# A change to a kernel

A Trainium2 kernel in raw Bass. Each change is traced through the code before it is run; then its result is given, and at the end why.

## The inputs

From the reference program:

~~~python
D_MODEL = 1024
BATCH = 1
SEQ = 256
DEPTH = 2
CHUNK = 64
EPS = 1e-6
HG_HEADS = 4
HG_DK = 128
HG_DV = 128
HG_WIDTH = HG_HEADS * HG_DV
SW_HEADS = 8
KV_HEADS = 2
GROUP = SW_HEADS // KV_HEADS
HEAD_DIM = 64
SW_WIDTH = SW_HEADS * HEAD_DIM
KV_WIDTH = KV_HEADS * HEAD_DIM
WINDOW = 128
W_CHUNKS = WINDOW // CHUNK
IN_WIDTH = 4 * HG_WIDTH + SW_WIDTH + 2 * KV_WIDTH + 2 * D_MODEL
D_FF = 3584
N_EXPERTS = 8
TOP_K = 2
N_DENSE = (DEPTH + 1) // 2
N_MOE = DEPTH // 2
PLE_DIM = 256
kernel_name = "hybrid_hgrn2_swa_moe_trunk"
_drawn_inputs = setup_inputs
def setup_inputs(seed: int = 0) -> dict:
    key = jax.random.key(seed)
    ks = jax.random.split(key, 24)
    f32 = jnp.float32
    def nrm(k, shape, fan_in):
        return jax.random.normal(k, shape, f32) * fan_in ** -0.5
    def gain(k, shape):
        return 1.0 + 0.02 * jax.random.normal(k, shape, f32)
    return {
        "x": jax.random.normal(ks[0], (BATCH, SEQ, D_MODEL), f32),
        "p": jax.random.normal(ks[1], (DEPTH, BATCH, SEQ, PLE_DIM), f32),
        "lb_logits": jax.random.normal(ks[2], (DEPTH, HG_WIDTH), f32),
        "g_mix": gain(ks[3], (DEPTH, D_MODEL)),
        "w_in": nrm(ks[4], (DEPTH, D_MODEL, IN_WIDTH), D_MODEL),
        "q_norm": gain(ks[5], (DEPTH, HEAD_DIM)),
        "k_norm": gain(ks[6], (DEPTH, HEAD_DIM)),
        "sinks": 0.5 * jax.random.normal(ks[7], (DEPTH, SW_HEADS), f32),
        "hgrn_norm": gain(ks[8], (DEPTH, HG_WIDTH)),
        "w_pa": nrm(ks[9], (DEPTH, HG_WIDTH, D_MODEL), HG_WIDTH),
        "w_pb": nrm(ks[10], (DEPTH, SW_WIDTH, D_MODEL), SW_WIDTH),
        "w_o": nrm(ks[11], (DEPTH, D_MODEL, D_MODEL), D_MODEL),
        "g_ffn": gain(ks[12], (DEPTH, D_MODEL)),
        "w_dense_gate": nrm(ks[13], (N_DENSE, D_MODEL, D_FF), D_MODEL),
        "w_dense_up": nrm(ks[14], (N_DENSE, D_MODEL, D_FF), D_MODEL),
        "w_dense_down": nrm(ks[15], (N_DENSE, D_FF, D_MODEL), D_FF),
        "w_router": nrm(ks[16], (N_MOE, D_MODEL, N_EXPERTS), D_MODEL),
        "w_moe_gate": nrm(ks[17], (N_MOE, N_EXPERTS, D_MODEL, D_FF), D_MODEL),
        "w_moe_up": nrm(ks[18], (N_MOE, N_EXPERTS, D_MODEL, D_FF), D_MODEL),
        "w_moe_down": nrm(ks[19], (N_MOE, N_EXPERTS, D_FF, D_MODEL), D_FF),
        "g_ple": gain(ks[20], (DEPTH, D_MODEL)),
        "w_ple_gate": nrm(ks[21], (DEPTH, D_MODEL, D_MODEL), D_MODEL),
        "w_ple_up": nrm(ks[22], (DEPTH, PLE_DIM, D_MODEL), PLE_DIM),
    }
def setup_inputs(seed=0):
    import zlib
    import numpy as np
    out = dict(_drawn_inputs(seed))
    spreads = {}
    factors = {'q_norm': 6.389, 'k_norm': 3.697, 'sinks': 8.0, 'g_ple': 8.0}
    for name, (base, spread) in spreads.items():
        noise = np.random.default_rng([zlib.crc32(name.encode()), seed]).standard_normal(out[name].shape)
        drawn = base * np.exp(spread * noise) if base else spread * noise
        out[name] = __import__('jax').numpy.asarray(drawn.astype(out[name].dtype))
    for name, factor in factors.items():
        out[name] = (out[name] * factor).astype(out[name].dtype)
    return out
~~~

## The kernel

This version passes the check below. Parts that the changes do not touch are left out, as marked.

~~~python
from contextlib import ExitStack
import concourse.bass as bass
from concourse import mybir
ALU = mybir.AluOpType
ACT = mybir.ActivationFunctionType
F32 = mybir.dt.float32
F32R = mybir.dt.float32r
I32 = mybir.dt.int32
U8 = mybir.dt.uint8
AX_X = mybir.AxisListType.X
P = 128
BANK = 512
EPS = 1e-6
CHUNK = 64
BLOCK = 32
HEADS = 4
SW_HEADS = 8
KV_HEADS = 2
HEAD_DIM = 64
TOP_K = 2
RAW_SLOTS = 6
SLOTS = 3
BIG = 96
SMALL = 64
UNIT = 2048
# ... lines 26 to 28 left out
def build_trunk(nc, x_in, p_in, lb_logits, g_mix, w_in, q_norm, k_norm, sinks, hgrn_norm, w_pa, w_pb, w_o,
                g_ffn, w_dense_gate, w_dense_up, w_dense_down, w_router, w_moe_gate, w_moe_up, w_moe_down,
                g_ple, w_ple_gate, w_ple_up, out):
    _, SEQ, D = x_in.shape
# ... lines 33 to 35 left out
    D_FF = w_dense_gate.shape[2]
    EXPERTS = w_moe_gate.shape[1]
    TILES = SEQ // P
    KD = D // P
    HW = HEADS * P
    SW = SW_HEADS * HEAD_DIM
    KV = KV_HEADS * HEAD_DIM
    STEPS = D_FF // BANK
    EXTRA = 6
    PAIRS = EXPERTS // 2
    TAIL = EXPERTS - 2
# ... lines 47 to 60 left out
    def in_units(layer):
        units = []
        for c0, width in IN_COLUMNS:
            per = UNIT // width
# ... lines 65 to 82 left out
    def mixer_units(gate, up, down):
        units = []
        for s in range(STEPS):
            units += column_units(gate, s) + column_units(up, s)
            if s:
                units += down_units(down, s - 1)
        return units + down_units(down, STEPS - 1)
    DENSE_UNITS = mixer_units(w_dense_gate[0], w_dense_up[0], w_dense_down[0])
    MIX0 = 0
    DENSE0 = len(MIX_UNITS[0])
    PLE0 = DENSE0 + len(DENSE_UNITS)
# ... lines 94 to 135 stand in the diff
    LEVEL_COUNT = len(LEVEL_HALF)
    FIRST_PARTS = [(0, 0, 1), (0, 1, 1), (0, 2, 1), (0, 3, 1), (1, 0, 2), (1, 2, 2)]
    FIRST_ENDS = [(0, 3), (1, 2)]
# ... lines 139 to 153 left out
    with ExitStack() as ctx:
        def sb(name, shape, dt=F32):
# ... lines 156 to 166 stand in the diff
        inner = [sb("inner_hi", [P, 4 * SEQ], F32R), sb("inner_lo", [P, 4 * SEQ], F32R)]
        innerT = [a[:, :].rearrange("p (k t) -> p k t", k=4) for a in inner]
        arena = sb("arena", [P, 4096 + 3584 + 5120 + 1536 + 1280])
        wide = arena[:, 0:4096]
        q_tok = wide[:, 0:1024].rearrange("p (t n) -> p t n", t=TILES)
# ... lines 172 to 181 stand in the diff
        silu_g = toks[:, 0:1024].rearrange("p (t n) -> p t n", t=TILES)
        i_tok = toks[:, 1024:2048].rearrange("p (t n) -> p t n", t=TILES)
# ... lines 184 to 190 stand in the diff
        big_slots = deep[:, 872:872 + 3 * ITEMS * 2].rearrange("p (g i c) -> p g i c", g=3, i=ITEMS)
        small_slots = deep[:, 964:964 + ITEMS * 2].rearrange("p (i c) -> p i c", i=ITEMS)
# ... lines 193 to 197 left out
        sw_sq = att[:, 0:TILES * (SW + KV)].rearrange("p (t n) -> p t n", t=TILES)
# ... lines 199 to 205 stand in the diff
        kbT = qk_mem[:, 1024:1280]
        pick = qk_mem[:, 768:1024].rearrange("p (t s) -> p t s", t=TILES)
        p_tok = sb("p_tok", [P, TILES, PLE])
        ident = sb("ident", [P, P])
# ... lines 210 to 212 left out
        LEVELS = [16, 8, 4, 2, 1]
# ... lines 214 to 221 stand in the diff
        q_scale = sb("q_scale", [P, DEPTH])
        lb = sb("lb", [P, DEPTH, HEADS])
        lb_rest = sb("lb_rest", [P, DEPTH, HEADS])
        lb_tmp = sb("lb_tmp", [P, 6, HEADS])
# ... lines 226 to 258 left out
        counts = sb("counts", [P, EXPERTS])
# ... lines 260 to 286 left out
        ps = ctx.enter_context(nc.psum_tensor("ps", [P, 8, BANK], F32))
        x_rows = nc.dram_tensor("x_rows", [SEQ + P, D], F32)
        x_sum = nc.dram_tensor("x_sum", [SEQ + P, D], F32)
        slot_rows = nc.dram_tensor("slot_rows", [P * ITEMS, 2], F32)
# ... lines 291 to 320 stand in the diff
        ones_written = sem("ones_written")
# ... lines 322 to 324 left out
        spot_filled = [sem(f"spot{n}_filled") for n in range(SPOTS)]
        end_filled = [sem(f"end{n}_filled") for n in range(2)]
# ... lines 327 to 332 stand in the diff
        first_low = sem("first_low")
        high_ready = sem("high_ready")
        low_ready = sem("low_ready")
        units_used = sem("units_used")
# ... lines 337 to 420 left out
        gathered = sem("gathered")
        first_hT_ready = sem("first_hT_ready")
        second_hT_ready = sem("second_hT_ready")
        silu_ready = sem("silu_ready")
        item_act_ready = sem("item_act_ready")
        item_act_turned = sem("item_act_turned")
        item_aT_ready = sem("item_aT_ready")
        tokens_ready = sem("tokens_ready")
        sum_rows_ready = sem("sum_rows_ready")
        slots_loaded = sem("slots_loaded")
# ... lines 431 to 443 left out
        ple_up_taken = sem("ple_up_taken")
# ... lines 445 to 455 left out
        def _(sp):
# ... lines 457 to 479 left out
            sp.dma_start(router[:, :, :], w_router[0].rearrange("(k p) e -> p k e", p=P)).then_inc(router_loaded, 16)
            sp.dma_start(sink_row[:, :, :], sinks.unsqueeze(0).to_broadcast([P, DEPTH, SW_HEADS])).then_inc(router_loaded, 16)
            def load_p(layer):
                sp.dma_start(p_tok[:, :, :], p_in[layer, 0].rearrange("(t p) d -> p t d", p=P)).then_inc(p_loaded, 16)
# ... lines 484 to 486 left out
            sp.wait_ge(p_transposed, 1)
            load_p(1)
            for n, source in enumerate(MIX_UNITS[1]):
                load_unit(MIX1 + n, source)
            sp.wait_ge(hgrn_out, TILES * DEPTH)
# ... lines 492 to 508 stand in the diff
            sp.wait_ge(rows_stored, 32)
            sp.dma_start(end_raw(0).rearrange("p (k n) -> p k n", n=D), PLE_UNITS[1][0]).then_inc(first_end_filled, 16)
            sp.wait_ge(routed, 1)
            later_items = sp.value_load(n_items_i[0:1, 0:1], min_val=EXPERTS - 1, max_val=EXPERTS + EXTRA - 1)
            with sp.Fori(0, later_items) as t:
# ... lines 514 to 516 left out
                for n, source in enumerate(expert_pieces(expert(w_moe_gate), expert(w_moe_up), expert(w_moe_down))):
                    if n in BEHIND:
                        sp.wait_ge(pieces_used, t * ITEM_PIECES + (ITEM_PIECES + BEHIND[n] + 1))
                    else:
                        sp.wait_ge(pieces_used, t * ITEM_PIECES + (BEHIND_BEFORE[n] + 1))
                    load_expert(n, source)
            sp.wait_ge(pieces_used, later_items * ITEM_PIECES + (DOWN0 + 1))
            for n in range(1, GATE_UNITS):
                if n == GATE_UNITS - 1:
                    sp.wait_ge(low_ready, UP1 + 2)
                sp.dma_start(end_raw(n).rearrange("p (k n) -> p k n", n=D), PLE_UNITS[1][n]).then_inc(end_filled[(n - 1) % 2], 16)
# ... lines 528 to 533 left out
        def _(pool):
# ... lines 535 to 559 left out
            def fetch_slots():
# ... lines 561 to 617 left out
                tail = pool.value_load(n_items_i[0:1, 1:2], min_val=1, max_val=EXTRA + 1)
# ... lines 619 to 642 left out
        def _(act_e):
# ... lines 644 to 658 left out
            def norm(n, gain, used):
                def high(ks):
# ... lines 661 to 786 left out
            def dense():
# ... lines 788 to 799 left out
                for part in range(2):
                    keep_up(DENSE0 + item_down(STEPS - 2) + part)
                    act_e.wait_ge(act_transposed, TILES * STEPS)
                    act_e.wait_ge(units_used, DENSE0 + item_down(STEPS - 2) + part + 1)
                    if part:
                        act_e.wait_ge(actT_ready, TILES * (STEPS - 1) + part)
                    nc.scalar.activation(last_act(innerT[0], part), last_act_ps(part), ACT.Copy).then_inc(actT_high, 1)
                keep_up(PLE0 - 1)
            def take_ple_up(t):
                act_e.wait_ge(ple_up_tiles, t + 1)
                nc.scalar.activation(ple_up[:, t, :], banks(2 * t, 2), ACT.Copy).then_inc(ple_up_taken, 1)
            def experts():
# ... lines 812 to 817 left out
                act_e.wait_ge(gathered, 2)
                nc.scalar.activation(item_hT[:, 4:8, :], banks(UP).rearrange("p (k s) -> p k s", k=4)[:, :, 0:BIG],
                                     ACT.Copy).then_inc(second_hT_ready, 1)
                take_ple_up(1)
                act_e.wait_ge(top_ready, 1)
# ... lines 823 to 834 stand in the diff
                                             ACT.Copy).then_inc(second_hT_ready, 1)
                def take_y(n_rows, at):
                    act_e.wait_ge(pieces_used, at(ITEM_PIECES, ITEM_PIECES))
                    act_e.wait_ge(sum_rows_ready, at(1, 1))
                    if n_rows == BIG:
                        for g in range(3):
                            cols = slice(g * D // 4, (g + 1) * D // 4)
                            last = nc.scalar.activation(y_rows[:, cols], big_y[g], ACT.Copy, scale=gate_now[:, g:g + 1])
                    else:
# ... lines 844 to 851 stand in the diff
                    take_y(SMALL, small)
# ... lines 853 to 862 stand in the diff
                    if n:
# ... lines 864 to 870 stand in the diff
                high_of(1)
                high_of(2)
            def end_high():
                act_e.wait_ge(end_filled[0], 32)
                act_e.wait_ge(units_used, UP1 + 1)
                nc.scalar.activation(w_hi[:, UP1 % SLOTS, :], end_raw(SLOTS), ACT.Copy).then_inc(high_ready, 1)
            def embedding(layer):
# ... lines 878 to 887 left out
                if layer == 0:
                    act_e.wait_ge(units_used, base + GATE_UNITS)
# ... lines 890 to 949 left out
        def _(dve):
# ... lines 951 to 963 left out
            def low(part, full, cols):
# ... lines 965 to 1036 left out
            def exponents(j):
# ... lines 1038 to 1049 left out
                else:
                    ev = e.rearrange("p (h c j) -> p h c j", h=HEADS, c=4)
                    bv = bT.rearrange("p (h c j) -> p h c j", h=HEADS, c=4)
                    def end(c):
# ... lines 1054 to 1320 left out
            def place_codes():
                tokens = [P, TILES, EXPERTS]
                def each(a):
# ... lines 1324 to 1350 left out
            def order_items():
                table = [P, ITEMS, EXPERTS]
                numbers = column[:, 0:ITEMS].unsqueeze(2).to_broadcast(table)
                def each(a):
# ... lines 1355 to 1366 left out
            def experts():
                route()
                gather_part(1, BIG)
                order_experts()
# ... lines 1371 to 1380 stand in the diff
                def small_rows(i):
                    nc.vector.tensor_scalar(sum_rows[:, 0:1], small_slots[:, bass.ds(i, 1), 0], 2.0, half_of[:, 0:1], ALU.mult, ALU.add)
                    nc.vector.tensor_copy(gate_now[:, 0:1], small_slots[:, bass.ds(i, 1), 1]).then_inc(sum_rows_ready, 1)
# ... lines 1384 to 1399 stand in the diff
                    def first_rows():
# ... lines 1401 to 1404 left out
                    def second_rows():
# ... lines 1406 to 1413 stand in the diff
                        dve.wait_ge(small_sums, 32 + 16 * (PAIRS - 1))
# ... lines 1415 to 1423 stand in the diff
                    link(nc.vector.tensor_copy(token_now[:, 0:1], small_slots[:, bass.ds(tail + TAIL, 1), 0]))
                    link(nc.vector.tensor_scalar(token_now[:, 1:2], token_now[:, 0:1], -float(P), None, ALU.add))
                item(SMALL, final, 0, final_rows)
                for t in range(TILES):
                    last = nc.vector.tensor_scalar(spread[t], column[:, :], token_now[:, t:t + 1], None, ALU.is_equal)
                last.then_inc(spread_ready, 1)
# ... lines 1430 to 1436 stand in the diff
                    tile, half = PIECES[piece]
                    dve.wait_ge(item_combined, SPREAD_COUNT[piece])
# ... lines 1439 to 1449 left out
            def end_low():
                dve.wait_ge(high_ready, UP1 + SLOTS + 1)
                nc.vector.tensor_tensor(w_lo[:, UP1 % SLOTS, :], end_raw(SLOTS), w_hi[:, UP1 % SLOTS, :].bitcast(F32),
                                        ALU.subtract).then_inc(low_ready, 1)
            def split_p():
                dve.wait_ge(pT_high, 1)
                low(inner, banks(P_BANK[0]), (slice(None), slice(0, PLE * TILES))).then_inc(pT_ready, 1)
            def embedding(layer):
# ... lines 1458 to 1467 left out
                for piece, (t, half) in enumerate(PIECES):
                    cols = slice(half * BANK, (half + 1) * BANK)
                    if layer:
                        dve.wait_ge(ple_gate_ready, TILES + piece + 1)
                        up = ple_up[:, t, cols]
                    else:
# ... lines 1474 to 1479 left out
                        up = banks(4 + 2 * t + half)
# ... lines 1481 to 1519 left out
        def _(pe):
            def products(o, x_parts, x_cols, n, width, k, cols, first, last):
                parts = [a[:, n % SLOTS, :].rearrange("p (k n) -> p k n", n=width)[:, k, cols] for a in (w_hi, w_lo)]
# ... lines 1523 to 1529 left out
            def piece_products(o, x_parts, x_cols, n, k, cols, first, last):
                parts = [a[:, n % SLOTS, :].rearrange("p (k n) -> p k n", n=D)[:, k, cols] for a in (w_hi, w_lo)]
# ... lines 1532 to 1534 left out
            def mm(o, lhsT, rhs, start, stop, second_in_bank=False):
                return nc.tensor.matmul(o, lhsT, rhs, start=start, stop=stop, skip_group_check=second_in_bank)
# ... lines 1537 to 1605 left out
            def first_products(k):
                whole = (0, k) in FIRST_ENDS
                outs = [banks(COLUMN_BANK[F] + t) for t in range(TILES)]
                high, low = (a[:, 0, k * BANK:(k + 1) * BANK] for a in (w_hi, w_lo))
# ... lines 1610 to 1622 left out
            def column_unit(n0, u, width, bank0, norm=None):
                per = UNIT // width
# ... lines 1625 to 1645 left out
            def level_product(layer, g):
# ... lines 1647 to 1649 left out
                if g == 0:
                    pe.wait_ge(q_taken, layer + 1)
                    left, right = kT, qT
# ... lines 1653 to 1694 left out
            def attention_out(layer, a):
# ... lines 1696 to 1698 left out
                for h in range(SW_HEADS):
                    d0 = h // 4 * HEAD_DIM
                    for n, queries in enumerate(CHUNKS):
                        if a and n == 0:
                            values = v_window[:, d0:d0 + HEAD_DIM]
                        else:
                            values = qkv[:, a, SW + KV + d0:SW + KV + d0 + HEAD_DIM]
# ... lines 1706 to 1807 left out
            def dense():
                def down_unit(s, u):
                    for kk in range(2):
                        k = 2 * u + kk
                        for t in range(TILES):
                            for half in range(2):
                                last = products(banks(2 * t + half), innerT, columns(k, t), DENSE0 + item_down(s) + u, D,
                                                kk, slice(half * BANK, (half + 1) * BANK), s == 0 and k == 0, False)
                    last.then_inc(units_used, 1)
                def flip_act(s):
                    for t in range(TILES):
                        pe.wait_ge(act_ready, TILES * s + t + 1)
                        for k in range(4):
                            last = nc.tensor.transpose(banks(6 + t)[:, k * P:(k + 1) * P], act[t][:, k * P:(k + 1) * P], ident[:, :])
                        last.then_inc(act_transposed, 1)
# ... lines 1823 to 1853 left out
            def route():
# ... lines 1855 to 1873 left out
                earlier_places, places, counts = (banks(TRA)[:, n * EXPERTS:(n + 1) * EXPERTS] for n in range(3))
# ... lines 1875 to 1885 left out
            def gather_first():
                pe.wait_ge(picks_ready, 1)
                for k in range(KD):
# ... lines 1889 to 1891 left out
                    if k % 4 == 3:
                        last.then_inc(gathered, 1)
# ... lines 1894 to 1896 left out
            def experts():
# ... lines 1898 to 1901 left out
                ple_up_tile(1, [(1, 0), (1, 1)])
# ... lines 1903 to 1986 stand in the diff
                    for half, own in enumerate(CHUNKS):
                        mm(banks(2 * t + half), spread[t][own, :], y_rows[own, 0:BANK], True, True).then_inc(item_combined, 1)
# ... lines 1989 to 2037 left out
~~~

## The check

Each version is built for the chip and then run in the instruction-level simulator with its race detector on. The run must end, and the outputs must be finite and agree with the reference within bounds. A version can fail by a data race, a semaphore race, a deadlock, NaN or inf, wrong values, a read of memory that it has not written, or a refusal by the build. The simulator fills memory that was never written with NaN and refuses most reads of bytes that still belong to an earlier tile. The race detector takes semaphore waits and drains, with what follows from them, as order. Queue order serves between TensorE's matmuls and transposes, except in the row-tile case below; on another engine it does not order a compute instruction's write after an earlier compute instruction's read, whatever the distance. It also counts as data races, when nothing orders them, two engines on one PSUM bank and 32-partition quadrant, reads included; two matmuls from different row tiles of one tiling mode into one bank and quadrant; and two Pool instructions in which different Q7 cores both read or both write the same 16 partitions, the cores being counted from each operand's start partition. A wait on an engine's compute instruction covers its earlier compute instructions. Most reads of SBUF or PSUM bytes last written under another tensor's name are refused, padding included.

## Change 1, to the kernel above

~~~diff
--- before.py
+++ after.py
@@ -94,42 +94,52 @@
     MIX1 = PLE0 + len(PLE_UNITS[0])
     UP1 = MIX1 + len(MIX_UNITS[1])
     MIX_AT = [MIX0, MIX1]
-    WIDTHS = [2 * D, D_FF - 2 * D]
-    STEP_AT = [0, WIDTHS[0]]
-    ROWS_EACH = [width // BANK for width in WIDTHS]
     QUARTERS = 4
-    GATE0, UP0, GATE1, UP_1, DOWN0, DOWN1 = 0, KD, 2 * KD, 3 * KD, 4 * KD, 4 * KD + QUARTERS
-    ITEM_PIECES = DOWN1 + QUARTERS
-    assert WIDTHS[1] == 3 * BANK and KD == 8
+    QUARTER = D_FF // QUARTERS
+    HALF = QUARTER // 2
+    ROWS_EACH = QUARTER // P
+    DOWN_ROWS = [range(0, 4), range(4, ROWS_EACH)]
+    GATE0, UP0, DOWN0 = 0, KD, 2 * KD
+    ITEM_PIECES = DOWN0 + 2 * QUARTERS
+    GROUP_BANKS = [(6, 7), (4, 5), (2, 3)]
+    assert HALF <= BANK and ROWS_EACH == 7 and KD == 2 * QUARTERS == 8
     def expert_pieces(gate, up, down):
-        def columns_of(w, s):
-            return [w[k * P:(k + 1) * P, STEP_AT[s]:STEP_AT[s] + WIDTHS[s]] for k in range(KD)]
-        def downs_of(s):
-            n = P * ROWS_EACH[s]
-            return [down[STEP_AT[s] + u * n:STEP_AT[s] + (u + 1) * n, :].rearrange("(p k) n -> p k n", k=ROWS_EACH[s])
-                    for u in range(QUARTERS)]
-        return columns_of(gate, 0) + columns_of(up, 0) + columns_of(gate, 1) + columns_of(up, 1) + downs_of(0) + downs_of(1)
-    HALF_ITEM = KD * 2
-    BEHIND_BEFORE = {GATE0: DOWN0, GATE0 + 1: DOWN0}
-    BEHIND_BEFORE.update({GATE0 + 2 + k: DOWN0 + 1 + k // 2 for k in range(6)})
-    BEHIND_BEFORE.update({UP0 + k: DOWN1 + (8 * k + 7) // 12 for k in range(6)})
-    BEHIND = {UP0 + 6: GATE0, UP0 + 7: GATE0 + 1, DOWN0: UP0 + 7}
-    BEHIND.update({GATE1 + k: GATE0 + 2 + (6 * k + 5) // 8 for k in range(KD)})
-    BEHIND.update({UP_1 + k: UP0 + (6 * k + 5) // 8 for k in range(KD)})
-    BEHIND.update({DOWN0 + 1 + u: GATE1 + (16 * u + 15) // 6 for u in range(3)})
-    BEHIND.update({DOWN1 + u: UP_1 + 2 * u + 1 for u in range(QUARTERS)})
-    ARENA_SPOT = HALF_ITEM
-    AFTER_FIRST = [0, 1, 2, 6, 3, 4, 5, 7]
-    FILLED_BY = {GATE0: (ARENA_SPOT, 0), GATE0 + 1: (ARENA_SPOT + 1, 0),
-                 UP0 + 6: (ARENA_SPOT, 1), UP0 + 7: (ARENA_SPOT + 1, 1), DOWN0: (ARENA_SPOT + 1, 2)}
-    FILLED_BY.update({GATE0 + 2 + k: (k, 0) for k in range(6)})
-    FILLED_BY.update({UP0 + k: (KD + k, 0) for k in range(6)})
-    FILLED_BY.update({GATE1 + k: (AFTER_FIRST[k], k not in (3, 7)) for k in range(KD)})
-    FILLED_BY.update({UP_1 + k: (KD + AFTER_FIRST[k], k not in (3, 7)) for k in range(KD)})
-    FILLED_BY.update({DOWN0 + 1: (2, 2), DOWN0 + 2: (4, 2), DOWN0 + 3: (5, 2)})
-    FILLED_BY.update({DOWN1: (KD + 1, 2), DOWN1 + 1: (KD + 2, 2), DOWN1 + 2: (KD + 4, 2), DOWN1 + 3: (KD + 5, 2)})
-    SPOTS = HALF_ITEM + 2
-    FILLS = [sum(by == spot for by, _ in FILLED_BY.values()) for spot in range(SPOTS)]
+        def rows_of(w):
+            return [w[k * P:(k + 1) * P, :] for k in range(KD)]
+        def downs_of(q):
+            neighbours = down[q * QUARTER:(q + 1) * QUARTER, :].rearrange("(p r) n -> p r n", r=ROWS_EACH)
+            return [neighbours[:, js[0]:js[-1] + 1, :] for js in DOWN_ROWS]
+        return rows_of(gate) + rows_of(up) + [piece for q in range(QUARTERS) for piece in downs_of(q)]
+    DOWN_SIZE = [len(DOWN_ROWS[u % 2]) * D for u in range(2 * QUARTERS)]
+    DOWN_AT = [0] + [sum(DOWN_SIZE[1:u]) for u in range(1, 2 * QUARTERS)]
+    RING = (KD - 1) * D_FF
+    assert sum(DOWN_SIZE[1:]) <= RING and max(D_FF, DOWN_SIZE[0]) <= 2 * UNIT
+    def last_down_over(end):
+        return DOWN0 + max(u for u in range(1, 2 * QUARTERS) if DOWN_AT[u] < end)
+    SPOTS = KD
+    TURNS = 3
+    BEHIND_BEFORE = {GATE0: DOWN0}
+    BEHIND_BEFORE.update({GATE0 + k: last_down_over(k * D_FF) for k in range(1, KD)})
+    BEHIND = {UP0 + k: GATE0 + k for k in range(KD)}
+    BEHIND.update({DOWN0 + u: UP0 + u for u in range(2 * QUARTERS)})
+    assert all(DOWN_AT[u] + DOWN_SIZE[u] <= u * D_FF for u in range(1, 2 * QUARTERS))
+    def each_of(counts):
+        return counts if isinstance(counts, tuple) else (counts, counts)
+    def of_pair(t, n_rows):
+        def at(counts, off):
+            big, small = each_of(counts)
+            return t * (big + small) + (off if n_rows == BIG else big + off)
+        return at
+    def of_extra(t):
+        def at(counts, off):
+            big, small = each_of(counts)
+            return t * big + ((PAIRS - 1) * (big + small) + off)
+        return at
+    FIRST_PARTS_UNDER = {1: (0, 1), 2: (0, 1, 2), 3: (0, 1, 2), 4: (2,)}
+    LAST_IN_SLOT = [UP1 - 1 - (UP1 - 1 - slot) % SLOTS for slot in range(SLOTS)]
+    FIRST_RING = sorted(((k, max(LAST_IN_SLOT[slot] for slot in under)) for k, under in FIRST_PARTS_UNDER.items()), key=lambda a: a[1])
+    BY_GROUP = (3, 2)
+    BEHIND_LAST_GROUP = (4, 2)
     def raw_at(n):
         return (n - UP1) % RAW_SLOTS
     LEVEL_HALF = [64, 32, 16, 8, 4, 2, 1, 128]
@@ -156,11 +166,15 @@
             return ctx.enter_context(nc.sbuf_tensor(name, shape, dt))
         def sem(name):
             return ctx.enter_context(nc.semaphore(name))
+        w_hi = sb("w_hi", [P, SLOTS, UNIT], F32R)
+        ring_at = nc.sbuf_base - 4 * SLOTS * UNIT
+        w_lo = sb("w_lo", [P, SLOTS, UNIT], F32R)
         raw = sb("raw", [P, RAW_SLOTS, UNIT])
-        parts_at = nc.sbuf_base
-        w_hi = sb("w_hi", [P, SLOTS, UNIT], F32R)
-        w_lo = sb("w_lo", [P, SLOTS, UNIT], F32R)
-        whole = nc.alloc_sbuf_tensor_at("whole", [P, 2, SLOTS, UNIT], F32, offset=parts_at)
+        sc_small = sb("sc_small", [P, HEADS * TILES, BLOCK])
+        sw_mask = sb("sw_mask", [P, P])
+        v_window = sb("v_window", [P, KV])
+        ring = nc.alloc_sbuf_tensor_at("ring", [P, RING], F32, offset=ring_at)
+        assert nc.sbuf_base - ring_at >= 4 * RING
         x = sb("x", [P, TILES, D])
         normed = sb("normed", [P, TILES, D])
         hT = [sb("hT_hi", [P, KD, SEQ], F32R), sb("hT_lo", [P, KD, SEQ], F32R)]
@@ -172,10 +186,10 @@
         f_tok = wide[:, 1024:2048].rearrange("p (t n) -> p t n", t=TILES)
         branch = wide.rearrange("p (t n) -> p t n", t=TILES)
         act = [wide[:, n * BANK:(n + 1) * BANK] for n in range(2)]
-        item_act = wide[:, 0:3 * BANK]
-        spread = [wide[:, 3 * BANK + t * P:3 * BANK + (t + 1) * P] for t in range(TILES)]
+        item_act = wide[:, 0:3 * QUARTER]
+        spread = [wide[:, 3 * QUARTER + t * P:3 * QUARTER + (t + 1) * P] for t in range(TILES)]
         x_gained = wide[:, 0:2048].rearrange("p (t n) -> p t n", t=TILES)
-        x_slots = wide[:, 2048:3072]
+        x_slots = x[:, 0, :]
         gain_rows = wide[:, 2048:3072]
         y_rows = wide[:, 3072:3072 + 3 * D // 4]
         toks = arena[:, 4096:7680]
@@ -184,7 +198,7 @@
         qkv = toks[:, 2048:3584].rearrange("p (t n) -> p t n", t=TILES)
         ple_gate = toks[:, 0:2048].rearrange("p (t n) -> p t n", t=TILES)
         up_weights = toks[:, 0:UNIT].rearrange("p (k n) -> p k n", n=D)
-        item_aT = [toks[:, 0:3 * BANK], toks[:, 3 * BANK:3 * BANK + 3 * WIDTHS[1] // 4]]
+        item_aT = toks[:, 0:3 * QUARTER]
         item_hT = toks[:, 2816:3584].rearrange("p (k s) -> p k s", k=KD)
         deep = arena[:, 7680:12800]
         p_whole = deep[:, 0:PLE * TILES]
@@ -199,7 +213,6 @@
         score_mem = arena[:, 12800:14336]
         sc_tile = score_mem[:, 0:1024].rearrange("p (n t) -> p n t", t=P)
         sc_second = sc_tile[:, :, CHUNK:P]
-        sc_small = sb("sc_small", [P, HEADS * TILES, BLOCK])
         sc_cross = score_mem[:, 1024:1536].rearrange("p (n t) -> p n t", t=P)
         qk_mem = arena[:, 14336:15616]
         qbT = qk_mem[:, 0:1024].rearrange("p (h t) -> p h t", h=HEADS)
@@ -214,8 +227,6 @@
         masks = sb("masks", [P, 1 + len(LEVELS), BLOCK], U8)
         int_a = toks[:, 0:P].bitcast(I32)
         int_b = toks[:, P:2 * P].bitcast(I32)
-        sw_mask = sb("sw_mask", [P, P])
-        v_window = sb("v_window", [P, KV])
         before = sb("before", [P, EXPERTS, EXPERTS])
         param_rows = sb("param_rows", [P, P])
         params = sb("params", [P, P])
@@ -291,30 +302,24 @@
         GATE, UP, TRA, TRB = 4, 5, 6, 7
         def banks(b, n=1):
             return ps[:, b:b + n, :].rearrange("p b n -> p (b n)")
-        small_mem = arena[:, 10752:10752 + 2 * UNIT]
-        raw_mem = raw[:, :, :].rearrange("p s n -> p (s n)")
-        whole_mem = whole[:, :, :, :].rearrange("p a s n -> p (a s n)")
-        def in_piece(s, of_up, k):
-            if s:
-                return (raw_mem if of_up else whole_mem)[:, k * WIDTHS[1]:(k + 1) * WIDTHS[1]]
-            if of_up:
-                return raw_mem[:, k * UNIT:(k + 1) * UNIT] if k < 6 else small_mem[:, (k - 6) * UNIT:(k - 5) * UNIT]
-            return small_mem[:, k * UNIT:(k + 1) * UNIT] if k < 2 else whole_mem[:, (k - 2) * UNIT:(k - 1) * UNIT]
-        def down_piece(s, u):
-            n = ROWS_EACH[s] * D
-            if s:
-                mem = raw_mem[:, u * n:(u + 1) * n]
-            else:
-                mem = whole_mem[:, (u - 1) * n:u * n] if u else small_mem
-            return mem.rearrange("p (k n) -> p k n", n=D)
-        expert_mem = [in_piece(s, of_up, k) for s in range(2) for of_up in (False, True) for k in range(KD)]
-        expert_mem += [down_piece(s, u) for s in range(2) for u in range(QUARTERS)]
+        arena_spot = arena[:, 10752:10752 + 2 * UNIT]
+        def in_piece(k):
+            return ring[:, (k - 1) * D_FF:k * D_FF] if k else arena_spot[:, 0:D_FF]
+        def down_piece(u):
+            mem = ring[:, DOWN_AT[u]:DOWN_AT[u] + DOWN_SIZE[u]] if u else arena_spot[:, 0:DOWN_SIZE[0]]
+            return mem.rearrange("p (r n) -> p r n", n=D)
+        expert_mem = [in_piece(k) for k in range(KD)] * 2 + [down_piece(u) for u in range(2 * QUARTERS)]
+        def group_ps(b):
+            low, high = GROUP_BANKS[b]
+            return ps[:, low:high + 1, 0:HALF]
+        def group_act(b):
+            return item_act[:, b * QUARTER:(b + 1) * QUARTER].rearrange("p (h n) -> p h n", h=2)
         first_end = normed.rearrange("p t n -> p (t n)")
         def end_raw(n):
-            return small_mem[:, (n - 1) % 2 * UNIT:((n - 1) % 2 + 1) * UNIT] if n else first_end
+            return arena_spot[:, (n - 1) % 2 * UNIT:((n - 1) % 2 + 1) * UNIT] if n else first_end
         def last_act(a, part):
             return a[:, 2 * part:2 * part + 2, :].rearrange("p k (t c) -> p k t c", t=TILES)
-        big_y = [banks(0)[:, 0:D // 4], banks(0)[:, D // 4:D // 2], banks(7)[:, 0:D // 4]]
+        big_y = [banks(0)[:, 0:D // 4], banks(0)[:, D // 4:D // 2], banks(1)[:, 0:D // 4]]
         def last_act_ps(part):
             return ps[:, 6:8, :].rearrange("p t (k c) -> p k t c", k=4)[:, 2 * part:2 * part + 2]
         x_loaded = [sem(f"x_pair{j}_loaded") for j in range(KD // 2)]
@@ -327,6 +332,7 @@
         first_end_filled = sem("first_end_filled")
         up_weights_filled = sem("up_weights_filled")
         pieces_used = sem("pieces_used")
+        groups_done = sem("groups_done")
         raw_filled = [sem(f"raw{s}_filled") for s in range(RAW_SLOTS)]
         first_filled = [sem(f"first{k}_filled") for k in range(UNIT // BANK - 1)]
         first_high = sem("first_high")
@@ -492,17 +498,16 @@
             sp.wait_ge(ya_transposed, DEPTH)
             sp.dma_start(up_weights, PLE_UNITS[1][GATE_UNITS]).then_inc(up_weights_filled, 16)
             def load_expert(n, source):
-                sp.dma_start(expert_mem[n], source).then_inc(spot_filled[FILLED_BY[n][0]], 16)
+                sp.dma_start(expert_mem[n], source).then_inc(spot_filled[n % SPOTS], 16)
             first = expert_pieces(w_moe_gate[0, 0], w_moe_up[0, 0], w_moe_down[0, 0])
             load_expert(GATE0, first[GATE0])
-            load_expert(GATE0 + 1, first[GATE0 + 1])
-            for k in range(RAW_SLOTS):
-                sp.wait_ge(low_ready, UP1 - RAW_SLOTS + k + 1)
-                load_expert(UP0 + k, first[UP0 + k])
-            sp.wait_ge(units_used, UP1)
-            for k in range(2, KD):
+            for k, freed in ((5, 3), (6, 5), (7, 6)):
+                sp.wait_ge(low_ready, UP1 - RAW_SLOTS + freed)
                 load_expert(GATE0 + k, first[GATE0 + k])
-            for n in range(UP0 + 6, ITEM_PIECES):
+            for k, unit in FIRST_RING:
+                sp.wait_ge(units_used, unit + 1)
+                load_expert(GATE0 + k, first[GATE0 + k])
+            for n in range(UP0, ITEM_PIECES):
                 sp.wait_ge(pieces_used, BEHIND[n] + 1)
                 load_expert(n, first[n])
             sp.wait_ge(gathered, 2)
@@ -823,12 +828,13 @@
                 for t in range(TILES):
                     nc.scalar.activation(gate_w[:, t, :], gate_w[:, t, :], ACT.Exp, scale=rstd[:, t:t + 1]).then_inc(route_exps, 1)
                 def item(n_rows, at, next_rows):
-                    blocks = 3 if n_rows == BIG else 2
-                    for s, gates_done in ((0, GATE0 + KD), (1, GATE1 + KD)):
-                        n = WIDTHS[s] // QUARTERS
-                        act_e.wait_ge(pieces_used, at(ITEM_PIECES, gates_done))
-                        nc.scalar.activation(item_act[:, 0:blocks * n].rearrange("p (b n) -> p b n", n=n), ps[:, GATE:GATE + blocks, 0:n],
-                                             ACT.Silu).then_inc(silu_ready, 1)
+                    groups = 3 if n_rows == BIG else 2
+                    for b in range(groups):
+                        if b < groups - 1:
+                            act_e.wait_ge(groups_done, at(BEHIND_LAST_GROUP, b + 1))
+                        else:
+                            act_e.wait_ge(pieces_used, at(ITEM_PIECES, UP0))
+                        nc.scalar.activation(group_act(b), group_ps(b), ACT.Silu).then_inc(silu_ready, 1)
                     if next_rows:
                         act_e.wait_ge(gathered, at(2, 4))
                         nc.scalar.activation(item_hT[:, 4:8, 0:next_rows], banks(UP).rearrange("p (k s) -> p k s", k=4)[:, :, 0:next_rows],
@@ -844,8 +850,7 @@
                         last = nc.scalar.activation(y_rows[:, 0:BANK], banks(0), ACT.Copy, scale=gate_now[:, 0:1])
                     last.then_inc(y_ready, 1)
                 with act_e.Fori(0, PAIRS - 1) as t:
-                    big = lambda per, off: t * (2 * per) + off
-                    small = lambda per, off: t * (2 * per) + (per + off)
+                    big, small = of_pair(t, BIG), of_pair(t, SMALL)
                     item(BIG, big, SMALL)
                     take_y(BIG, big)
                     item(SMALL, small, BIG)
@@ -853,10 +858,10 @@
                 act_e.wait_ge(routed, 1)
                 tail = act_e.value_load(n_items_i[0:1, 1:2], min_val=1, max_val=EXTRA + 1)
                 with act_e.Fori(0, tail) as t:
-                    extra = lambda per, off: t * per + (TAIL * per + off)
+                    extra = of_extra(t)
                     item(BIG, extra, BIG)
                     take_y(BIG, extra)
-                final = lambda per, off: tail * per + (TAIL * per + off)
+                final = of_extra(tail)
                 item(SMALL, final, 0)
                 def high_of(n):
                     spot = (UP1 + n) % SLOTS
@@ -864,7 +869,7 @@
                         act_e.wait_ge(end_filled[n - 1], 16)
                     else:
                         act_e.wait_ge(first_end_filled, 16)
-                    act_e.wait_ge(pieces_used, final(ITEM_PIECES, DOWN0 + 2 + spot // 2))
+                    act_e.wait_ge(pieces_used, final(ITEM_PIECES, last_down_over((spot + 1) * UNIT) + 1))
                     nc.scalar.activation(w_hi[:, spot, :], end_raw(n), ACT.Copy).then_inc(high_ready, 1)
                 high_of(0)
                 take_y(SMALL, final)
@@ -1371,10 +1376,12 @@
                 place_codes()
                 place_gates()
                 order_items()
-                def turn_out(s, at, blocks):
-                    taken = blocks * WIDTHS[s] // QUARTERS
-                    dve.wait_ge(item_act_turned, at(2, s + 1))
-                    nc.vector.tensor_copy(item_aT[s][:, 0:taken], banks(1, 3)[:, 0:taken]).then_inc(item_aT_ready, 1)
+                def turn_out(b, at):
+                    dve.wait_ge(item_act_turned, at(BY_GROUP, b + 1))
+                    low, high = GROUP_BANKS[b]
+                    cut = b * QUARTER + BANK
+                    nc.vector.tensor_copy(item_aT[:, b * QUARTER:cut], banks(low))
+                    nc.vector.tensor_copy(item_aT[:, cut:(b + 1) * QUARTER], banks(high)[:, 0:QUARTER - BANK]).then_inc(item_aT_ready, 1)
                 def big_rows(i):
                     nc.vector.tensor_scalar(sum_rows[:, :], big_slots[:, :, bass.ds(i, 1), 0], 4.0, quarter[:, 0:1], ALU.mult, ALU.add)
                     nc.vector.tensor_copy(gate_now[:, :], big_slots[:, :, bass.ds(i, 1), 1]).then_inc(sum_rows_ready, 1)
@@ -1384,16 +1391,17 @@
                 def next_tokens(i):
                     nc.vector.tensor_copy(slot_token[:, :], slots[:, bass.ds(i, 1), 0]).then_inc(tokens_ready, 1)
                 def item(n_rows, at, next_rows, bookkeeping):
-                    blocks = 3 if n_rows == BIG else 2
-                    for s, ups_done in ((0, UP0 + KD), (1, UP_1 + KD)):
-                        n = WIDTHS[s] // QUARTERS
-                        acts = item_act[:, 0:blocks * n].rearrange("p (b n) -> p b n", n=n)
-                        dve.wait_ge(pieces_used, at(ITEM_PIECES, ups_done))
-                        dve.wait_ge(silu_ready, at(2, s + 1))
-                        nc.vector.tensor_tensor(acts, acts, ps[:, 1:1 + blocks, 0:n], ALU.mult).then_inc(item_act_ready, 1)
-                        turn_out(s, at, blocks)
-                        if s == 0:
-                            bookkeeping()
+                    groups = 3 if n_rows == BIG else 2
+                    bookkeeping()
+                    for b in range(groups):
+                        if b < groups - 1:
+                            dve.wait_ge(groups_done, at(BEHIND_LAST_GROUP, groups + b))
+                        else:
+                            dve.wait_ge(pieces_used, at(ITEM_PIECES, DOWN0))
+                        dve.wait_ge(silu_ready, at(BY_GROUP, b + 1))
+                        nc.vector.tensor_tensor(group_act(b), group_act(b), group_ps(b), ALU.mult).then_inc(item_act_ready, 1)
+                    for b in range(groups):
+                        turn_out(b, at)
                     if next_rows:
                         gather_part(at(2, 3), next_rows)
                 with dve.Fori(0, PAIRS - 1) as t:
@@ -1406,8 +1414,8 @@
                         dve.wait_ge(big_sums, t * 48 + 48)
                         small_rows(t * 2 + 1)
                         next_tokens(t * 2 + 2)
-                    item(BIG, lambda per, off: t * (2 * per) + off, SMALL, first_rows)
-                    item(SMALL, lambda per, off: t * (2 * per) + (per + off), BIG, second_rows)
+                    item(BIG, of_pair(t, BIG), SMALL, first_rows)
+                    item(SMALL, of_pair(t, SMALL), BIG, second_rows)
                 tail = dve.value_load(n_items_i[0:1, 1:2], min_val=1, max_val=EXTRA + 1)
                 with dve.Fori(0, tail) as t:
                     def extra_rows():
@@ -1415,9 +1423,8 @@
                         dve.wait_ge(big_sums, t * 48 + 48 * (PAIRS - 1))
                         big_rows(t + TAIL)
                         next_tokens(t + (TAIL + 1))
-                    item(BIG, lambda per, off: t * per + (TAIL * per + off), BIG, extra_rows)
-                def final(per, off):
-                    return tail * per + (TAIL * per + off)
+                    item(BIG, of_extra(t), BIG, extra_rows)
+                final = of_extra(tail)
                 def final_rows():
                     dve.wait_ge(big_sums, tail * 48 + 48 * (PAIRS - 1))
                     small_rows(tail + TAIL)
@@ -1430,7 +1437,7 @@
                 def low_of(n):
                     dve.wait_ge(high_ready, UP1 + n + 1)
                     spot = (UP1 + n) % SLOTS
-                    dve.wait_ge(pieces_used, final(ITEM_PIECES, DOWN0 + 3 + (spot + 1) // 2))
+                    dve.wait_ge(pieces_used, final(ITEM_PIECES, last_down_over((SLOTS + spot + 1) * UNIT) + 1))
                     nc.vector.tensor_tensor(w_lo[:, spot, :], end_raw(n), w_hi[:, spot, :].bitcast(F32), ALU.subtract).then_inc(low_ready, 1)
                 low_of(0)
                 def add_last(piece):
@@ -1903,84 +1910,87 @@
                 def item(n_rows, at, next_rows):
                     big = n_rows == BIG
                     parts = BLOCKS if big else CHUNKS
-                    blocks = 3 if big else 2
+                    groups = 3 if big else 2
                     def wait_filled(piece):
-                        spot, turn = FILLED_BY[piece]
-                        pe.wait_ge(spot_filled[spot], at(16 * FILLS[spot], 16 * turn + 16))
-                    def in_products(s, of_up, bank, behind_half=None):
-                        n = WIDTHS[s] // QUARTERS
+                        pe.wait_ge(spot_filled[piece % SPOTS], at(16 * TURNS, 16 * (piece // SPOTS) + 16))
+                    def in_products(of_up):
                         for k in range(KD):
-                            piece = (2 * s + of_up) * KD + k
+                            piece = of_up * UP0 + k
                             wait_filled(piece)
                             if piece == GATE0:
                                 pe.wait_ge(first_hT_ready, at(1, 1))
                                 pe.wait_ge(second_hT_ready, at(1, 1))
-                            if behind_half is not None and k == KD // 2:
-                                behind_half()
-                            weights = expert_mem[piece]
-                            for b in range(blocks):
-                                for q, part in enumerate(parts):
-                                    left = item_hT[:, k, b * BLOCK:(b + 1) * BLOCK] if big else item_hT[:, k, 0:SMALL]
-                                    c = q if big else 2 * q + b
-                                    last = mm(banks(bank + b)[part, 0:n], left, weights[:, c * n:(c + 1) * n], k == 0, k == KD - 1)
+                            for b in range(groups):
+                                if k == 0 and of_up:
+                                    pe.wait_ge(silu_ready, at(BY_GROUP, b + 1))
+                                elif k == 0 and b == 2:
+                                    pe.wait_ge(ple_up_taken, TILES)
+                                left = item_hT[:, k, b * BLOCK:(b + 1) * BLOCK] if big else item_hT[:, k, 0:SMALL]
+                                for half, bank in enumerate(GROUP_BANKS[b]):
+                                    for q, part in enumerate(parts):
+                                        at_column = (q if big else 2 * q + b) * QUARTER + half * HALF
+                                        last = mm(banks(bank)[part, 0:HALF], left, expert_mem[piece][:, at_column:at_column + HALF],
+                                                  k == 0, k == KD - 1)
+                                if k == KD - 1 and b < groups - 1:
+                                    last.then_inc(groups_done, 1)
                             last.then_inc(pieces_used, 1)
-                    def flip_act(s):
-                        pe.wait_ge(item_act_ready, at(2, s + 1))
-                        n, each = WIDTHS[s] // QUARTERS, ROWS_EACH[s]
-                        for b in range(blocks):
-                            neighbours = item_act[:, b * n:(b + 1) * n].rearrange("p (c r) -> p r c", r=each)
-                            for j in range(each):
-                                last = nc.tensor.transpose(banks(1, 3)[:, (b * each + j) * P:(b * each + j + 1) * P], neighbours[:, j, :],
-                                                           ident[:, :])
+                    def flip_act(b):
+                        pe.wait_ge(item_act_ready, at(BY_GROUP, b + 1))
+                        neighbours = item_act[:, b * QUARTER:(b + 1) * QUARTER].rearrange("p (c r) -> p r c", r=ROWS_EACH)
+                        for r in range(ROWS_EACH):
+                            bank = GROUP_BANKS[b][r * P // BANK]
+                            last = nc.tensor.transpose(banks(bank)[:, r * P % BANK:r * P % BANK + P], neighbours[:, r, :], ident[:, :])
                         last.then_inc(item_act_turned, 1)
-                    def down_unit(s, u):
-                        wait_filled((DOWN1 if s else DOWN0) + u)
-                        each = ROWS_EACH[s]
-                        for j in range(each):
-                            weights = down_piece(s, u)[:, j, :]
-                            begins, ends = s == 0 and u == 0 and j == 0, s == 1 and u == QUARTERS - 1 and j == each - 1
+                    def turned(b, r, part):
+                        return item_aT[:, (b * ROWS_EACH + r) * P:(b * ROWS_EACH + r + 1) * P][:, part]
+                    def down_products(u, bs):
+                        q = u // 2
+                        for j, r in enumerate(DOWN_ROWS[u % 2]):
+                            weights = down_piece(u)[:, j, :]
+                            begins, ends = u == 0 and r == 0, u == 2 * QUARTERS - 1 and r == ROWS_EACH - 1
                             if big:
-                                for g in range(3):
-                                    left = item_aT[s][:, (g * each + j) * P:(g * each + j + 1) * P][:, parts[u]]
-                                    for q, part in enumerate(parts):
-                                        last = mm(big_y[g][part], left, weights[:, q * D // 4:(q + 1) * D // 4], begins and g != 1, ends, g == 1)
+                                for b in bs:
+                                    for c, part in enumerate(parts):
+                                        last = mm(big_y[b][part], turned(b, r, parts[q]), weights[:, c * D // 4:(c + 1) * D // 4],
+                                                  begins and b != 1, ends, b == 1)
                             else:
-                                b = u % 2
-                                left = item_aT[s][:, (b * each + j) * P:(b * each + j + 1) * P][:, parts[u // 2]]
                                 for h, part in enumerate(parts):
-                                    last = mm(banks(0)[part], left, weights[:, h * BANK:(h + 1) * BANK], begins, ends)
-                        last.then_inc(pieces_used, 1)
-                    in_products(0, 0, GATE)
-                    pe.wait_ge(ple_up_taken, TILES)
-                    in_products(0, 1, 1)
-                    pe.wait_ge(silu_ready, at(2, 1))
-                    in_products(1, 0, GATE, lambda: flip_act(0))
-                    pe.wait_ge(item_aT_ready, at(2, 1))
-                    in_products(1, 1, 1)
+                                    last = mm(banks(0)[part], turned(q % 2, r, parts[q // 2]), weights[:, h * BANK:(h + 1) * BANK],
+                                              begins, ends)
+                        return last
+                    in_products(0)
+                    in_products(1)
+                    for b in range(groups):
+                        flip_act(b)
                     pe.wait_ge(y_ready, at(1, 1))
-                    down_unit(0, 0)
-                    flip_act(1)
-                    down_unit(0, 1)
-                    if next_rows:
-                        pe.wait_ge(slots_loaded, at(16, 16))
-                        for k in range(KD):
-                            last = nc.tensor.transpose(banks(GATE, 2)[:, k * P:k * P + BIG], x_slots[0:BIG, k * P:(k + 1) * P],
-                                                       ident[0:BIG, 0:BIG])
-                            if k % 4 == 3:
-                                last.then_inc(gathered, 1)
-                    down_unit(0, 2)
-                    down_unit(0, 3)
-                    pe.wait_ge(item_aT_ready, at(2, 2))
-                    for u in range(QUARTERS):
-                        down_unit(1, u)
+                    wait_filled(DOWN0)
+                    if big:
+                        pe.wait_ge(item_aT_ready, at(BY_GROUP, 2))
+                        down_products(0, (0, 1))
+                        pe.wait_ge(item_aT_ready, at(BY_GROUP, 3))
+                        down_products(0, (2,)).then_inc(pieces_used, 1)
+                    else:
+                        pe.wait_ge(item_aT_ready, at(BY_GROUP, 1))
+                        down_products(0, (0,)).then_inc(pieces_used, 1)
+                        pe.wait_ge(item_aT_ready, at(BY_GROUP, 2))
+                    for u in range(1, 2 * QUARTERS):
+                        if u == 2 and next_rows:
+                            pe.wait_ge(slots_loaded, at(16, 16))
+                            for k in range(KD):
+                                last = nc.tensor.transpose(banks(GATE, 2)[:, k * P:k * P + BIG], x_slots[0:BIG, k * P:(k + 1) * P],
+                                                           ident[0:BIG, 0:BIG])
+                                if k % 4 == 3:
+                                    last.then_inc(gathered, 1)
+                        wait_filled(DOWN0 + u)
+                        down_products(u, range(groups)).then_inc(pieces_used, 1)
                 for t in range(PAIRS - 1):
-                    item(BIG, lambda per, off: t * (2 * per) + off, SMALL)
-                    item(SMALL, lambda per, off: t * (2 * per) + (per + off), BIG)
+                    item(BIG, of_pair(t, BIG), SMALL)
+                    item(SMALL, of_pair(t, SMALL), BIG)
                 pe.wait_ge(routed, 1)
                 tail = pe.value_load(n_items_i[0:1, 1:2], min_val=1, max_val=EXTRA + 1)
                 with pe.Fori(0, tail) as t:
-                    item(BIG, lambda per, off: t * per + (TAIL * per + off), BIG)
-                item(SMALL, lambda per, off: tail * per + (TAIL * per + off), 0)
+                    item(BIG, of_extra(t), BIG)
+                item(SMALL, of_extra(tail), 0)
                 pe.wait_ge(spread_ready, 1)
                 pe.wait_ge(y_ready, tail + (TAIL + 2))
                 for t in range(TILES):
~~~

### Trace

1. Hunks in order.
   - Constants: 24 pieces per item, new `BEHIND`, `BEHIND_BEFORE`, `FIRST_RING`, `of_pair`, `of_extra`.
   - Allocation: `ring` laid over `w_hi`, `w_lo`, `raw`, `sc_small`, `sw_mask`, `v_window`.
   - Views: `item_act` is wide 0:2688, `spread` wide 2688:2944, `x_slots` is `x[:, 0, :]`, `item_aT` one tensor.
   - PSUM: group banks (6,7), (4,5), (2,3); `big_y` in banks 0 and 1. New semaphore `groups_done`.
   - SP: first loads and `spot_filled[n % SPOTS]`.
   - ACT: Silu per group, new `high_of` wait.
   - DVE: `bookkeeping()` first, products per group, `turn_out(b)`, new `low_of` wait.
   - PE: gate, up, flips and down rewritten.

2. Sizes. `QUARTER` is 896, `HALF` 448, `ROWS_EACH` 7, down pieces are 4096 and 3072 words alternately. `DOWN_AT` is 0, 0, 3072, 7168, 10240, 14336, 17408, 21504, ending at 24576; `RING` is 25088. The assert on `u * D_FF` gives 3072<=3584, 7168<=7168, 10240<=10752, 14336<=14336, 17408<=17920, 21504<=21504, 24576<=25088. All hold.

3. Does the ring fit its hosts? `w_hi` and `w_lo` are 24576 bytes each and `raw` 49152, so 98304. `sc_small` adds 1024, `sw_mask` 512, `v_window` 512: 100352, which is 4*25088 exactly. `ring_at` is read after `w_hi` and stepped back by its 24576 bytes. The size assert holds with equality, and the total allocation is unchanged.

4. Do the first loads overwrite live weights? In words, `w_hi` is 0:6144, `w_lo` 6144:12288, `raw` 12288:24576. Gate 5 covers 14336:17920, raw slots 1 and 2, units UP1-5 and UP1-4; its wait is `low_ready` UP1-3. Gate 6 covers slots 2 to 4 and waits for UP1-1. Gate 7 covers slots 4 and 5 and the three small tensors, and waits for UP1. Gate 1 is under slots 0,1; gates 2 and 3 under all three; gate 4 under `w_lo` slot 2 and raw slot 0, the latter already freed by the earlier low waits. `LAST_IN_SLOT` is the last unit of each slot. These close.

5. Can gate 7 overwrite `sw_mask` or `v_window` while attention of layer 1 reads them? The last low half of the mixer takes a slot in `w_lo` that unit UP1-4 must have left. `w_o` is 8192 words per partition, four units, so UP1-4 is a `w_o` unit if `w_o` closes the list, as the inputs suggest; the list itself is left out. Its left operand needs attention finished. `sp.wait_ge(hgrn_out, TILES * DEPTH)` also precedes, for `sc_small`. No contrary line is printed.

6. Reuse in steady state. Up k waits for gate k on the same bytes. Down u ends within u*3584, so up pieces through u are enough. Next gate k waits for `last_down_over(k * D_FF)`: down 2, 2, 4, 4, 6, 6, 7 for k=1..7, and down 0 for k=0. Each index is at least k, so every earlier fill of semaphore k has been waited on before the next: values 16, 32, 48 per item never mix. `wait_filled` asks `16 * (piece // SPOTS) + 16`, which agrees.

7. Counts. `groups_done` rises by 4 in a big item and 2 in a small one. Big at t=0: Silu waits 1, 2, then `pieces_used` 8; DVE waits 3, 4, then `pieces_used` 16. Small at t=0: base 4, so Silu waits 5 and DVE 6. Middle t=1 big: base 6. Extras: base 18 + 4t; the final base is 18 + 4*tail. `BY_GROUP` (3,2): bases 0, 3, 5, then 15 + 3t. `ITEM_PIECES` as a scalar gives 48 per pair and 144 before the extras. All totals match the increments.

8. PSUM inside an item. Up group b overwrites gate group b only after `silu_ready` b+1. Flip b writes the same banks after `item_act_ready` b+1, given once the multiply has read them. `turn_out` copies 512 words of the low bank and 384 of the high one, matching transposes r 0..3 and 4..6. Down writes banks 0 and 1 only. The next item's gates write 6,7 and 4,5 after PE waited for the last `item_aT_ready`; the gather into banks 4,5 at u=2 is also behind it, and its readers are waited by `first_hT_ready` and `second_hT_ready`. Banks 2,3 wait for `ple_up_taken`, which also covers bank 1 for the first big item. Bank 0 and bank 1 across items wait for `y_ready`.

9. Accumulation. Big: `begins and b != 1` clears bank 0 at b=0; b=1 then finds its columns' bits clear and overwrites, the first idiom that the Trainium skill's PSUM page allows. Splitting u=0 into (0,1) and (2,) keeps that order, and b=2 has its own bank. Small starts once at u=0, r=0. Gate groups start per bank and quadrant.

10. Values. Piece column quarter q sits on partitions `parts[q]`; transposing "p (c r) -> p r c" puts column c*7+r at partition c, and the down view "(p r) n" has row p*7+r. Small uses quarter 2q+b in the gates and `turned(q % 2, r, parts[q // 2])` in the downs, the same mapping. Operands are 448 wide, within a bank, and the multiply has one PSUM input.

11. First use of bank 7. Earlier the gates began in 4,5,6 and bank 7 waited for `y_ready`; now gate group 0 writes 7 after only the hT waits. Could a DVE read of TRB from routing be open? The printed routing results lie in `banks(TRA)`, bank 6, which the old gates also overwrote at this point. TRB's use in routing is left out; no printed line shows a late reader.

12. Early `bookkeeping()`. Could tokens let the next gather overwrite `x_slots` while PE transposes k=4..7, since `gather_part` waits only for the first half? `second_rows` first waits `big_sums` t*48+48, which follows the previous item's y and hence all its pieces; `extra_rows` and `final_rows` wait likewise. `first_rows` has its waits left out. For deadlock: the sums of item i-1 need only item i-1's y, and PE's finish of i-1 needs nothing from DVE's item i. Closes.

13. `x_slots` in `x`. Tile 0 must be saved before the first gather and rewritten before its next use. `x_sum` points to x being stored and read back, but those lines are left out. A read-back must follow the last accumulated sums, which follow PE's last read of `x_slots`. `item_act` growing over `gain_rows` is behind the gather that used the gained rows.

14. End. `high_of` spot 0 needs down 1, `low_of` spot 0 needs down 3 (7168 < 8192); both cover all ring readers of those bytes. `end_raw(1)` waits down 0 of the final item, the last user of `arena_spot`.

15. Counts, ring bytes and banks all agree. The riskiest new access is the gather into `x[:, 0, :]`, whose repeat behind `second_rows` is closed by `dve.wait_ge(big_sums, t * 48 + 48)`; next is bank 7 in the first gate, partly unseen. The forecast is a pass.

Verdict before the run: it passes the check (chance of passing: 75 in 100).

### Result

The version passed the check. It also gave the right result on a Trainium2 chip.

## Why change 1 passed

A near version was refused by the build:

~~~text
AssertionError: SBUF tensor ring_49 offset=16481 not aligned to 32
  line 2045, in kernel: build_trunk(nc, *args)
  line 176, in build_trunk: ring = nc.alloc_sbuf_tensor_at("ring", [P, RING], F32, offset=ring_at)
~~~

From that version to this one:

~~~diff
--- before.py
+++ after.py
@@ -102,5 +102,5 @@
     GATE0, UP0, DOWN0 = 0, KD, 2 * KD
     ITEM_PIECES = DOWN0 + 2 * QUARTERS
-    GROUP_BANKS = [(1, 6), (4, 5), (2, 3)]
+    GROUP_BANKS = [(6, 7), (4, 5), (2, 3)]
     assert HALF <= BANK and ROWS_EACH == 7 and KD == 2 * QUARTERS == 8
     def expert_pieces(gate, up, down):
@@ -167,6 +167,6 @@
         def sem(name):
             return ctx.enter_context(nc.semaphore(name))
-        ring_at = nc.sbuf_base
         w_hi = sb("w_hi", [P, SLOTS, UNIT], F32R)
+        ring_at = nc.sbuf_base - 4 * SLOTS * UNIT
         w_lo = sb("w_lo", [P, SLOTS, UNIT], F32R)
         raw = sb("raw", [P, RAW_SLOTS, UNIT])
@@ -312,5 +312,5 @@
         def group_ps(b):
             low, high = GROUP_BANKS[b]
-            return ps[:, low:high + 1:high - low, 0:HALF]
+            return ps[:, low:high + 1, 0:HALF]
         def group_act(b):
             return item_act[:, b * QUARTER:(b + 1) * QUARTER].rearrange("p (h n) -> p h n", h=2)
@@ -320,5 +320,5 @@
         def last_act(a, part):
             return a[:, 2 * part:2 * part + 2, :].rearrange("p k (t c) -> p k t c", t=TILES)
-        big_y = [banks(0)[:, 0:D // 4], banks(0)[:, D // 4:D // 2], banks(7)[:, 0:D // 4]]
+        big_y = [banks(0)[:, 0:D // 4], banks(0)[:, D // 4:D // 2], banks(1)[:, 0:D // 4]]
         def last_act_ps(part):
             return ps[:, 6:8, :].rearrange("p t (k c) -> p k t c", k=4)[:, 2 * part:2 * part + 2]
@@ -1924,6 +1924,6 @@
                                 if k == 0 and of_up:
                                     pe.wait_ge(silu_ready, at(BY_GROUP, b + 1))
-                                elif k == 0 and b != 1:
-                                    pe.wait_ge(ple_up_taken, TILES if b else 1)
+                                elif k == 0 and b == 2:
+                                    pe.wait_ge(ple_up_taken, TILES)
                                 left = item_hT[:, k, b * BLOCK:(b + 1) * BLOCK] if big else item_hT[:, k, 0:SMALL]
                                 for half, bank in enumerate(GROUP_BANKS[b]):
~~~

The place most easily broken is where `ring` begins. The near version read `ring_at = nc.sbuf_base` before `w_hi` was placed. The base then stood at 16481, which is 515 * 32 + 1, and the explicit `alloc_sbuf_tensor_at` refused it: `offset=16481 not aligned to 32`. The rule comes from the message.

This version reads the base after `w_hi` and steps back `4 * SLOTS * UNIT` = 24576 bytes, which is 768 * 32. The result is `w_hi`'s own start, to which the allocator likely rounded up, to 16512 if the base was again 16481. The kernel before change 1 had no such trouble: `parts_at = nc.sbuf_base` followed `raw`, whose 49152 bytes are a multiple of 32.

The length also holds. `w_hi`, `w_lo` and `raw` give 98304 bytes, and `sc_small`, `sw_mask` and `v_window` give 2048 more. The sum of 100352 equals `4 * RING`, so the size assert passes with nothing to spare.

The other differing lines change group banks, `big_y` and the `ple_up_taken` waits. The near build stopped before they could be exercised, so whether the old forms would fail was not run.

The trace in hindsight. The forecast was right. Steps 6 to 9 carry most of it, with spot, count and PSUM sums that recount correctly. Step 3 came nearest to the real risk: it noted that `ring_at` is "stepped back by its 24576 bytes" and closed the length at 100352, but did not test the start against an alignment of 32, which is what the near version broke.

Steps 5, 11, 12 and 13 rest in part on left-out lines: the `w_o` unit order, the use of TRB, `first_rows` and `gather_part`, and the saving and reading back of `x`. The pass settles these doubts for this check, and the right result on the chip agrees.

To carry over. When a tensor is placed by explicit offset over others, check that the offset is taken at an aligned point, such as the first host's own start, as well as that the hosts' bytes cover it.
